# A change to a kernel

A Trainium2 kernel in raw Bass. Each change is traced through the code before it is run; then its result is given, and at the end why.

## The inputs

From the reference program:

~~~python
D_MODEL = 1024
BATCH = 1
SEQ = 1024
DEPTH = 2
DEC_BATCH = 8
DEC_SEQ = 1
PAST_LEN = 256
PAGE_SIZE = 128
N_A_LAYERS = DEPTH // 2
N_B_LAYERS = DEPTH - N_A_LAYERS
HG_HEADS = 8
HG_DK = D_MODEL // HG_HEADS
HG_DV = D_MODEL // HG_HEADS
CHUNK = 64
DA_HEADS = 4
DA_HEAD_DIM = D_MODEL // (2 * DA_HEADS)
Q_BLOCK = 128
N_BUCKETS = 32
MAX_DISTANCE = 128
D_FF = ((-(-8 * D_MODEL // 3)) + 255) // 256 * 256
EPS = 1e-6
kernel_name = 'yoco_hgrn2_diffattn_decode_step'
_drawn_inputs = setup_inputs
def setup_inputs(seed: int = 0) -> dict:
    key = jax.random.key(seed)
    ks = jax.random.split(key, 26)
    n_pages = PAST_LEN // PAGE_SIZE
    n_used = DEC_BATCH * n_pages
    n_pool = n_used + max(1, n_used // 4)
    f32 = jnp.float32
    def nrm(k, shape, scale):
        return jax.random.normal(k, shape, f32) * scale
    def gain(k, shape):
        return 1.0 + 0.02 * jax.random.normal(k, shape, f32)
    kv_shape = (n_pool, PAGE_SIZE, DA_HEADS, 2 * DA_HEAD_DIM)
    page_table = jax.random.permutation(ks[5], n_pool)[:n_used].reshape(DEC_BATCH, n_pages).astype(jnp.int32)
    return {
        'x_prompt': nrm(ks[0], (BATCH, SEQ, D_MODEL), 1.0),
        'x_sample': nrm(ks[1], (DEC_BATCH, DEC_SEQ, D_MODEL), 1.0),
        'cache_k': nrm(ks[2], kv_shape, 1.0),
        'cache_v': nrm(ks[3], kv_shape, 1.0),
        'state_hgrn': nrm(ks[4], (N_A_LAYERS, DEC_BATCH, HG_HEADS, HG_DK, HG_DV), 0.3),
        'page_table': page_table,
        'w_in_a': nrm(ks[6], (N_A_LAYERS, D_MODEL, 4 * D_MODEL), D_MODEL ** -0.5),
        'lower_bound': nrm(ks[7], (N_A_LAYERS + 1, D_MODEL), 0.1),
        'gnorm_a': gain(ks[8], (N_A_LAYERS, D_MODEL)),
        'w_out_a': nrm(ks[9], (N_A_LAYERS, D_MODEL, D_MODEL), D_MODEL ** -0.5),
        'w_q_b': nrm(ks[10], (N_B_LAYERS, D_MODEL, D_MODEL), D_MODEL ** -0.5),
        'lambda_q1': nrm(ks[11], (N_B_LAYERS, DA_HEAD_DIM), 0.1),
        'lambda_k1': nrm(ks[12], (N_B_LAYERS, DA_HEAD_DIM), 0.1),
        'lambda_q2': nrm(ks[13], (N_B_LAYERS, DA_HEAD_DIM), 0.1),
        'lambda_k2': nrm(ks[14], (N_B_LAYERS, DA_HEAD_DIM), 0.1),
        'subln_b': gain(ks[15], (N_B_LAYERS, 2 * DA_HEAD_DIM)),
        'w_out_b': nrm(ks[16], (N_B_LAYERS, D_MODEL, D_MODEL), D_MODEL ** -0.5),
        'kv_norm': gain(ks[17], (D_MODEL,)),
        'w_kv': nrm(ks[18], (D_MODEL, 2 * D_MODEL), D_MODEL ** -0.5),
        'rel_bias': nrm(ks[19], (N_BUCKETS, DA_HEADS), 0.5),
        'norm_mix': gain(ks[20], (DEPTH, D_MODEL)),
        'norm_ffn': gain(ks[21], (DEPTH, D_MODEL)),
        'w_gate_up': nrm(ks[22], (DEPTH, D_MODEL, 2 * D_FF), D_MODEL ** -0.5),
        'w_down': nrm(ks[23], (DEPTH, D_FF, D_MODEL), D_FF ** -0.5),
        'norm_final': gain(ks[24], (D_MODEL,)),
    }
def setup_inputs(seed=0):
    import zlib
    import numpy as np
    out = dict(_drawn_inputs(seed))
    spreads = {}
    factors = {'gnorm_a': 4.17,
     'lambda_q2': 64.0,
     'lambda_k2': 29.721,
     'subln_b': 28.805,
     'kv_norm': 2.875,
     'norm_ffn': 2.76,
     'norm_final': 7.886,
     'lambda_q1': 2.81}
    for name, (base, spread) in spreads.items():
        noise = np.random.default_rng([zlib.crc32(name.encode()), seed]).standard_normal(out[name].shape)
        drawn = base * np.exp(spread * noise) if base else spread * noise
        out[name] = __import__('jax').numpy.asarray(drawn.astype(out[name].dtype))
    for name, factor in factors.items():
        out[name] = (out[name] * factor).astype(out[name].dtype)
    return out
~~~

## The kernel

This version passes the check below. Parts that the changes do not touch are left out, as marked.

~~~python
import math
from contextlib import ExitStack
import numpy as np
import concourse.bass as bass
from concourse import mybir
F32 = mybir.dt.float32
F32R = mybir.dt.float32r
BF16 = mybir.dt.bfloat16
I32 = mybir.dt.int32
ALU = mybir.AluOpType
ACT = mybir.ActivationFunctionType
AX = mybir.AxisListType.X
P = 128
D = 1024
C = D // P
SEQ = 1024
NB = SEQ // P
DEC = 8
T = SEQ + DEC
# ... lines 20 to 25 left out
AH = 4
# ... lines 27 to 30 left out
EPS = 1e-6
# ... lines 32 to 52 left out
def build(nc, i, o):
    ctx = ExitStack()
    with ctx:
        base = (nc.sbuf_base + 63) // 64 * 64
        cursor = [base]
        def at(name, shape, dt, offset):
            return nc.alloc_sbuf_tensor_at(name, shape, dt, offset=offset)
        def place(name, shape, dt=F32):
            size = int(np.prod(shape[1:])) * (2 if dt == BF16 else 4)
            t = at(name, shape, dt, cursor[0])
            cursor[0] += (size + 31) // 32 * 32
            return t
        x_at = cursor[0]
        X = place("resid", [P, C, T])
        xh_at = cursor[0]
# ... lines 68 to 73 left out
        WH = [place(f"w_hi{s}", [P, SLAB], F32R) for s in range(2)]
        WL = [place(f"w_lo{s}", [P, SLAB], F32R) for s in range(2)]
        rs_at = cursor[0]
        RS = place("rstd", [P, T])
        ident = place("ident", [P, P])
        ones = place("ones", [P, P])
        CT = place("vectors", [P, 80])
        lbv = place("lower_bound_cols", [P, C])
        oml = place("one_minus_lb", [P, C])
        tmp8 = place("tmp8", [P, 3 * C])
        lam = place("lam", [P, 8])
        epst = place("eps_col", [P, 1])
# ... lines 86 to 91 stand in the diff
        FS = place("f_s", [P, DEC])
        DL = place("chunk_decay", [P, NB])
        PT = place("page_ids", [1, DEC * NPG], I32)
        arena = (cursor[0] + 63) // 64 * 64
        assert arena + 65536 <= nc.sbuf_usable_end, (arena, nc.sbuf_usable_end)
        PS = ctx.enter_context(nc.psum_tensor("ps", [P, 8, 512], F32))
        x_spill = nc.dram_tensor("x_spill", (P, C * T), F32, kind="Internal").ap()
        o_spill = nc.dram_tensor("o_spill", (P, C * T), F32, kind="Internal").ap()
        dist_rows = nc.dram_tensor("dist_rows", (AH, 384), F32, kind="Internal").ap()
        IO_BEFORE = (NB + 1, NB)
        def sem(name):
            return ctx.enter_context(nc.semaphore(name))
# ... lines 104 to 177 left out
        at_s_full = sem("at_s_full")
        at_av_full = sem("at_av_full")
        at_turned = sem("at_turned")
        at_ot_turned = sem("at_ot_turned")
        rel_in = sem("rel_in")
        rel_ready = sem("rel_ready")
        dist_full = sem("dist_full")
        bias_ready = sem("bias_ready")
        at_logits = sem("at_logits")
        at_a = sem("at_a")
# ... lines 188 to 202 stand in the diff
        d_prod = sem("d_prod")
        d_a = sem("d_a")
        d_diag = sem("d_diag")
        d_o = sem("d_o")
# ... lines 207 to 244 left out
        OPENED = 1
# ... lines 246 to 254 left out
        S_K = S_F0 + 3 * NPAIR
        S_V, S_Q, S_WOB, S_F1 = S_K + 4, S_K + 8, S_K + 12, S_K + 16
# ... lines 257 to 293 left out
        KT = part("k_feat", [P, C, SEQ])
        VTOK = part("v_rows", [P, NB, D])
        SF = at("kv_chunk", [P, T], F32, x_at)
        TKS = at("k_rows", [P, NB, P], F32, x_at + T * 4)
        TSS = at("kv_rows_sample", [DEC, P], F32, x_at + T * 4 + 4096)
        QA = at("q_all", [P, C, T], F32, x_at)
# ... lines 300 to 307 stand in the diff
        DR = at("dist_vals", [AH, 384], F32, xh_at + 4352)
        KPG = [[at(f"k_page{s}{g}", [P, D], F32, arena + (2 * s + g) * 4096) for g in range(2)] for s in range(2)]
        VPG = [[at(f"v_page{s}{g}", [P, D], F32, arena + (4 + 2 * s + g) * 4096) for g in range(2)] for s in range(2)]
        KPT = [at(f"k_page_feat{g}", [P, C, P], F32, arena + (8 + g) * 4096) for g in range(2)]
# ... lines 312 to 329 left out
        YT = [at(f"y_rows{s}", [P, D], F32, xh_at + s * 4096) for s in range(2)]
        YS = at("y_rows_sample", [DEC, D], F32, xh_at + 8192)
# ... lines 332 to 337 left out
            return NORMS.index(ph)
        def whole_before(ph):
            return C * len([x for x in SCALINGS[:SCALINGS.index(ph)] if x not in ("woa", "wob")])
        def hi_before(ph):
# ... lines 342 to 347 stand in the diff
            eng.drain().then_inc(phase_done, 1)
            eng.wait_ge(phase_done, phases_through(name))
        @block.sync
        def _(sp):
            def slab(n, parts):
                sp.wait_ge(w_split, n + OPENED)
                for dst, src in parts:
                    sp.dma_start(dst, src).then_inc(w_staged, 16)
# ... lines 356 to 365 stand in the diff
                gu = i["w_gate_up"][l].rearrange("(k p) n -> p k n", p=P)
                dn = i["w_down"][l].rearrange("(j k p) n -> j p k n", k=2, p=P)
                def gate_up(n, c):
                    slab(n, [(st8[:, :, u, :], gu[:, :, bass.ds(c * P + u * DFF, P)]) for u in range(2)])
                def down(n, j):
                    slab(n, [(wd_st[:, u:u + 1, :], dn[bass.ds(j, 1), :, u:u + 1, :].squeeze(0))
                             for u in range(2)])
                gate_up(n0, 0)
                gate_up(n0 + 1, 1)
                with sp.Fori(0, NPAIR - 1) as j:
                    gate_up(j * 3 + n0 + 2, j * 2 + 2)
                    gate_up(j * 3 + n0 + 3, j * 2 + 3)
                    down(j * 3 + n0 + 4, j)
                down(n0 + 3 * NPAIR - 1, NPAIR - 1)
            x_rows = i["x_prompt"].rearrange("a (b p) d -> (a b) p d", p=P)
            for b in range(NB):
                sp.dma_start(xs[:, b, :], x_rows[b]).then_inc(chunk_in[b], 16)
            sp.dma_start(xss[:], i["x_sample"].rearrange("b a d -> (b a) d")).then_inc(xs_in, 16)
            with sp.Fori(0, HEADS) as h:
                for s in range(2):
                    slab(h * 2 + s, [(st8[:, :, u, :], w_in[:, :, bass.ds(h * P + (2 * s + u) * D, P)])
                                     for u in range(2)])
            square(S_WOA, 4, i["w_out_a"][0])
# ... lines 389 to 394 stand in the diff
            def pages(cache, dst, signal, j, s):
                for g in range(NPG):
                    pid = sp.value_load(PT[0:1, bass.ds(j * 4 + 2 * s + g, 1)], min_val=0,
                                        max_val=i["cache_k"].shape[0] - 1)
                    sp.dma_start(dst[s][g][:], cache[bass.ds(pid, 1)].squeeze(0)).then_inc(signal[s], 16)
            sp.wait_ge(pt_in, 16)
# ... lines 401 to 404 left out
            with sp.Fori(1, DEC // 2) as j:
                for s in range(2):
                    sp.wait_ge(pg_turned, j * 4 + (2 * s - 2))
                    pages(kc, KPG, k_page_in, j, s)
            with sp.Fori(1, DEC // 2) as j:
# ... lines 410 to 416 stand in the diff
                sp.wait_ge(io_copied[0], IO_BEFORE[0] + b + 1)
                sp.wait_ge(io_copied[1], IO_BEFORE[1] + b + 1)
                sp.dma_start(y_rows[b], YT[b % 2][:]).then_inc(y_out[b % 2], 16)
            sp.wait_ge(io_copied[0], IO_BEFORE[0] + NB + 1)
            sp.dma_start(o["y_sample"].rearrange("b a d -> (b a) d"), YS[:]).then_inc(y_out[0], 16)
            sp.wait_ge(y_out[0], 16 * (NB // 2 + 1))
            sp.wait_ge(y_out[1], 16 * NB // 2)
        @block.gpsimd
        def _(pool):
# ... lines 426 to 449 left out
            g.memset(stat[:], 0.0).then_inc(consts, 1)
            def split(n, s):
                pool.wait_ge(w_staged, n * 32 + 32)
                pool.wait_ge(w_used, n + 1)
                g.tensor_tensor(WH[s][:], WST[:], ones[:, 0:1].to_broadcast([P, SLAB]), ALU.mult).then_inc(w_hi, 1)
                pool.wait_ge(w_hi, n + 1)
                g.tensor_tensor(WL[s][:], WST[:], WH[s][:], ALU.subtract).then_inc(w_split, 1)
            def hg_gate(h):
                pool.wait_ge(hg_on, h)
                pool.wait_ge(hg_g_ready, h)
                g.tensor_tensor(O[:], O[:], G[:], ALU.mult).then_inc(hg_head_done, 1)
            def hg_head(h, first):
# ... lines 462 to 465 left out
                g.tensor_tensor(Q, RAW[:, 0, :], ones[:, 0:1].to_broadcast([P, T]), ALU.mult).then_inc(hg_q_ready, 1)
# ... lines 467 to 471 left out
                g.tensor_tensor(QE[:], Q[:, 0:SEQ], EB[:], ALU.mult).then_inc(hg_qe_ready, 1)
                pool.wait_ge(hg_nl_exp, h + 1)
                pool.wait_ge(hg_k_ready, h + 1)
                g.tensor_tensor(E[:, NL, :], E[:, NL, :], K[:, 0:SEQ], ALU.mult).then_inc(hg_nl_ready, 1)
                pool.wait_ge(hg_fs_ready, h + 1)
                pool.wait_ge(s0_in, h * 16 + 16)
                g.tensor_tensor(S0[:], S0[:], FS[:].unsqueeze(2).to_broadcast([P, DEC, P]), ALU.mult).then_inc(hg_s0f, 1)
# ... lines 479 to 496 left out
        def _(pe):
# ... lines 498 to 527 left out
            def projection(ph, n0, count):
                base = groups_before(ph)
                with pe.Fori(0, count // 2) as j:
                    pe.wait_ge(w_split, j * 2 + n0 + 1 + OPENED)
                    pe.wait_ge(proj_free, j * 12 + (base + 6))
                    first_slab(ph, n0 % 2, proj_full, j * 12 + base + OPENED)
                    pe.wait_ge(w_split, j * 2 + n0 + 2 + OPENED)
                    for m in range(2):
                        for t in range(NT):
                            pe.wait_ge(proj_free, j * 12 + (base + 6 + 3 * m + t + 1))
                            group((n0 + 1) % 2, m, t, 3 * m + t).then_inc(proj_full, 1)
# ... lines 539 to 608 left out
            pe.matmul(PS[:, 6, 0:2], ones[:], lam[:, 6:8], start=True, stop=True).then_inc(lam_full, 1)
# ... lines 610 to 634 left out
            def hg_turn_k(h, c):
                pe.wait_ge(hg_kt_ready, h * 8 + c + OPENED)
                pe.transpose(PS[:, 5, 0:P], E[:, NL, c * P:(c + 1) * P], ident[:]).then_inc(hg_klt_full, 1)
# ... lines 638 to 705 left out
            def kv(ph, n0):
                base, before = groups_before(ph), 0 if ph == "k" else 3 * C
                with pe.Fori(0, 2) as j:
                    for s in range(2):
                        pe.wait_ge(w_split, j * 2 + n0 + s + 1 + OPENED)
                        for m in range(2):
# ... lines 712 to 715 left out
                            for t in range(NT):
# ... lines 717 to 719 left out
                                group((n0 + s) % 2, m, t, t).then_inc(proj_full, 1)
# ... lines 721 to 724 left out
                            for b in range(NB):
                                last = pe.transpose(PS[:, 3 + b // 4, (b % 4) * P:(b % 4 + 1) * P], SF[:, b * P:(b + 1) * P], ident[:])
                                if b % 4 == 3:
                                    last.then_inc(chunk_turned, 1)
                            pe.transpose(PS[0:DEC, 5, 0:P], SF[:, SEQ:T], ident[:]).then_inc(chunk_turned, 1)
# ... lines 730 to 732 left out
            projection("q", S_Q, 4)
            barrier(pe, "q")
            pe.wait_ge(rel_in, 32)
            pe.wait_ge(rel_ready, 1)
# ... lines 737 to 778 stand in the diff
                    pe.wait_ge(k_page_in[s], j * 32 + 32)
                    for g in range(NPG):
                        pe.wait_ge(pg_copied, j * 4 + 2 * s + g + OPENED)
                        for m in range(C):
                            last = pe.transpose(PS[:, m // 4, (m % 4) * P:(m % 4 + 1) * P],
                                                KPG[s][g][:, m * P:(m + 1) * P], ident[:])
                        last.then_inc(pg_turned, 1)
                        pe.wait_ge(pg_copied, j * 4 + 2 * s + g + 1 + OPENED)
                        for m in range(C):
                            col = g * 64 + (m % 2) * 32 + (m // 2) * 8 + s
                            last = pe.matmul(PS[:, 2, bass.ds(j * 2 + col, 1)], KPT[g][:, m, :],
                                             QA[:, m, bass.ds(j * 2 + (SEQ + s), 1)], start=True, stop=True)
# ... lines 791 to 839 left out
        def _(act):
# ... lines 841 to 847 left out
            for name, r, n in rows:
                src = bass.AP(i[name].tensor, 0, [[P, n], [1, P]])
                act.dma_start(RS[r:r + n, 0:P], src).then_inc(vec_in, 16)
            act.dma_start(PT[:], bass.AP(i["page_table"].tensor, 0, [[DEC * NPG, 1], [1, DEC * NPG]])).then_inc(pt_in, 16)
            act.dma_start(c31[:], bass.AP(i["rel_bias"].tensor, (NBUCKET - 1) * AH, [[0, P], [1, AH]])).then_inc(c31_in, 16)
            for b in range(NB):
                act.wait_ge(io_full[0], b + 1)
                a.copy(X[:, 0:4, b * P:(b + 1) * P], PS[:, 0, :].rearrange("p (c n) -> p c n", c=4)).then_inc(io_copied[0], 1)
            act.wait_ge(io_full[0], NB + 1)
            a.copy(X[:, :, SEQ:T], PS[:, 0, 0:64].rearrange("p (c n) -> p c n", c=C)).then_inc(io_copied[0], 1)
            act.wait_ge(lb_diff, 1)
            a.activation(tmp8[:, 0:8], tmp8[:, 0:8], ACT.Exp)
            a.activation(tmp8[:, 16:24], tmp8[:, 16:24], ACT.Exp).then_inc(lb_exp, 1)
            act.wait_ge(lam_full, 1)
            a.activation(lam[:, 0:2], PS[:, 6, 0:2], ACT.Exp).then_inc(lam_exp, 1)
            barrier(act, "loaded")
            def norm(ph):
# ... lines 865 to 867 left out
                a.activation(rs3, PS[:, 0:NT, 0:TS], ACT.Ln, bias=epst[:], scale=1.0 / D).then_inc(norm_ln, 1)
                act.wait_ge(norm_ln, nth(ph) + 1)
                a.activation(RS[:], RS[:], ACT.Exp, scale=-0.5).then_inc(norm_rs, 1)
            def square_projection(ph):
                with act.Fori(0, C) as m:
                    act.wait_ge(proj_free, m * 3 + (groups_before(ph) + 9))
                    a.activation(SQ[:, bass.ds(m, 1), :], X[:, bass.ds(m, 1), :], ACT.Square).then_inc(norm_sq, 1)
            def square_ffn(ph):
                F = 0 if ph == "f0" else 2 * NPAIR
                with act.Fori(0, C) as m:
                    act.wait_ge(ffn_down_free, m * 3 + (F * 12 + 24 * (NPAIR - 1) + 5))
                    a.activation(XH32[:, bass.ds(m, 1), :], X[:, bass.ds(m, 1), :], ACT.Square).then_inc(norm_sq, 1)
            def split_hi(ph):
                for c in range(C):
                    act.wait_ge(whole_ready, whole_before(ph) + c + 1)
                    a.copy(XH[:, c, :], XL32[:, c, :]).then_inc(hi_ready, 1)
            def copy_projection(ph, count, dst):
                base = groups_before(ph)
                with act.Fori(0, count) as n:
                    for q in range(2 * NT):
                        m, t = q // NT, q % NT
                        act.wait_ge(proj_full, n * 6 + (base + q + 1) + OPENED)
                        a.copy(dst[:, bass.ds(n * 2 + m, 1), tile(t)], PS[:, q:q + 1, 0:TS]).then_inc(proj_free, 1)
            for c in range(C):
                a.activation(XH32[:, c, :], X[:, c, :], ACT.Square).then_inc(norm_sq, 1)
# ... lines 893 to 938 left out
            def hg_head(h, first, more):
# ... lines 940 to 951 left out
                a.activation(K, LN1[:], ACT.Exp, scale=-1.0).then_inc(hg_r_ready, 1)
# ... lines 953 to 957 left out
                a.activation(EB[:], B[:], ACT.Exp).then_inc(hg_eb_ready, 1)
                act.wait_ge(hg_nl_diff, h + 1)
                a.activation(E[:, NL, :], E[:, NL, :], ACT.Exp).then_inc(hg_nl_exp, 1)
                act.wait_ge(hg_logf_ready, h + 1)
                a.activation(FS[:], FS[:], ACT.Exp).then_inc(hg_fs_ready, 1)
                for l in range(NL):
# ... lines 964 to 966 left out
                    a.activation(el[:, :, 0, :], el[:, :, 0, :], ACT.Exp, scale=-1.0).then_inc(hg_eexp, 1)
# ... lines 968 to 979 left out
                a.copy(O[:, SEQ:T], PS[:, 6, 0:DEC]).then_inc(hg_o_copied, 1)
                act.wait_ge(hg_s1_ready, h * 8 + 8)
                act.dma_start(state_out[bass.ds(h, 1)].squeeze(0), S0[:]).then_inc(s1_out, 16)
                for c in range(NB):
# ... lines 984 to 988 left out
                    a.copy(O[:, c * P:(c + 1) * P], PS[:, 6, 0:P]).then_inc(hg_o_copied, 1)
# ... lines 990 to 994 left out
                act.dma_start(o["new_state_prompt"][0, 0][bass.ds(h, 1)].squeeze(0), ST[:]).then_inc(hg_state_out, 16)
                act.wait_ge(hg_o_copied, h * 9 + 9 + OPENED)
                a.activation(RS[:], O[:], ACT.Square).then_inc(hg_osq, 1)
# ... lines 998 to 1015 left out
            for c in range(C):
                act.wait_ge(chunk_in[c], 32)
                a.copy(XH[:, c, :], XL32[:, c, :]).then_inc(hi_ready, 1)
# ... lines 1019 to 1022 left out
            def ffn(ph):
                F = 0 if ph == "f0" else 2 * NPAIR
                def chunk(c, par, k, used):
# ... lines 1026 to 1030 left out
                    for t in range(NT):
                        act.wait_ge(ffn_prod, c * 3 + (F * 3 + t + 1))
                        a.copy(HH[par][:, k, tile(t)], HF[:, tile(t)]).then_inc(ffn_hh, 1)
# ... lines 1034 to 1046 left out
            def kv(ph, out_p, out_s):
# ... lines 1048 to 1050 left out
                with act.Fori(0, C) as m:
                    act.wait_ge(chunk_turned, m * 3 + done * 3 * C + OPENED)
                    act.wait_ge(chunk_kept, m + done * C + OPENED)
                    for t in range(NT):
                        act.wait_ge(proj_full, m * 3 + (base + t + 1) + OPENED)
                        a.copy(SF[:, tile(t)], PS[:, t, 0:TS]).then_inc(proj_free, 1)
                    act.wait_ge(proj_free, m * 3 + (base + 9))
                    if ph == "k":
                        a.copy(KT[:, bass.ds(m, 1), :], SF[:, 0:SEQ].unsqueeze(1))
                        a.copy(KS[:, bass.ds(m, 1), :], SF[:, SEQ:T].unsqueeze(1)).then_inc(chunk_kept, 1)
                    else:
                        a.copy(VSF[:, bass.ds(m, 1), :], SF[:, SEQ:T].unsqueeze(1)).then_inc(chunk_kept, 1)
                    act.wait_ge(rows_ready, m * 3 + (done * 3 * C + 3) + OPENED)
                    src = TKS[:] if ph == "k" else VTOK[:, :, bass.ds(m * P, P)]
                    act.dma_start(rows_p[:, :, bass.ds(m * P, P)], src).then_inc(rows_out, 16)
                    act.dma_start(rows_s[:, bass.ds(m * P, P)], TSS[:]).then_inc(rows_out, 16)
# ... lines 1067 to 1072 left out
            copy_projection("q", 4, QA)
            barrier(act, "q")
            act.dma_start(OH[:], i["distance_onehots"]).then_inc(rel_in, 16)
            act.dma_start(RBX[0:NBUCKET, :], i["rel_bias"]).then_inc(rel_in, 16)
            act.wait_ge(dist_ready, 1)
            act.dma_start(dist_rows, DR[:]).then_inc(bias_dma, 16)
# ... lines 1079 to 1126 stand in the diff
            with act.Fori(0, DEC) as b:
                for g in range(NPG):
                    act.wait_ge(pg_turned, b * 2 + g + 1)
                    act.wait_ge(pg_scored, b * 2 + OPENED)
                    for u in range(2):
                        last = a.copy(KPT[g][:, 4 * u:4 * u + 4, :], PS[:, u, :].rearrange("p (m n) -> p m n", m=4))
                    last.then_inc(pg_copied, 1)
            act.wait_ge(pg_scored, DEC * NPG + OPENED)
            a.copy(STS[:], PS[:, 2, 0:P].rearrange("p (g n) -> p g n", g=NPG)).then_inc(d_sts, 1)
            act.wait_ge(d_bias_full, 1)
            a.copy(DB[:], PS[0:64, 4, 0:PAST + 1]).then_inc(d_bias, 1)
            act.wait_ge(d_max, 1)
            a.activation(DLG[:], DLG[:], ACT.Exp, bias=DST[:, 0:1], accum_out=DST[:, 1:2]).then_inc(d_exp, 1)
            act.wait_ge(d_a_full, 1)
            a.copy(DAT[:], PS[:, 5, 0:P].rearrange("p (g n) -> p g n", g=NPG))
            a.copy(DAN[:], PS[:, 6, 0:64]).then_inc(d_at, 1)
            act.wait_ge(d_o, 1)
            a.activation(DSQ[:], DO[:], ACT.Square).then_inc(d_sq, 1)
            act.wait_ge(d_ss_full, 1)
            a.copy(DSQ[:].rearrange("p c b -> p (c b)"), PS[:, 3, 0:64]).then_inc(d_ss, 1)
            act.wait_ge(d_ss_sum, 1)
            a.activation(DRS[:], DRS[:], ACT.Ln, bias=epst[:], scale=1.0 / 256).then_inc(d_ln, 1)
            act.wait_ge(d_ln, 1)
            a.activation(DRS[:], DRS[:], ACT.Exp, scale=-0.5).then_inc(d_rstd, 1)
            barrier(act, "dattn")
            act.dma_start(X[:].rearrange("p c t -> p (c t)"), x_spill).then_inc(x_back, 16)
            for c in range(C):
                a.copy(XH[:, c, :], XL32[:, c, :]).then_inc(hi_ready, 1)
# ... lines 1155 to 1162 left out
            for b in range(NB):
# ... lines 1164 to 1166 left out
                a.copy(YT[b % 2][:, 0:512], PS[:, 4 + b % 2, :]).then_inc(io_copied[0], 1)
            act.wait_ge(ys_full, 1)
            a.copy(YS[:], PS[0:DEC, 0:2, :].rearrange("p u n -> p (u n)")).then_inc(io_copied[0], 1)
        @block.vector
        def _(dve):
# ... lines 1172 to 1183 left out
            v.tensor_tensor(lam[:, 7:8], CT[:, 76:77], CT[:, 77:78], ALU.mult).then_inc(lam_prod, 1)
# ... lines 1185 to 1200 left out
            def sum_chunk(ph, squares, c):
                dve.wait_ge(norm_sq, c + (nth(ph) * C + 1))
                dve.wait_ge(norm_acc, c + (nth(ph) * (C - 1) - 1))
                v.tensor_tensor(squares[:, 0:1, :], squares[:, 0:1, :], squares[:, bass.ds(c, 1), :] , ALU.add).then_inc(norm_acc, 1)
            def scale_split(ph, gain, split=True):
# ... lines 1206 to 1208 left out
                for c in range(C):
                    v.scalar_tensor_tensor(out=XL32[:, c, :], in0=X[:, c, :], scalar=vec(gain)[:, c:c + 1], in1=RS[:],
                                           op0=ALU.mult, op1=ALU.mult).then_inc(whole_ready, 1)
# ... lines 1212 to 1218 left out
            def residual_projection(ph, norm_ph):
                base = groups_before(ph)
                def add_chunk(n, m):
                    for t in range(NT):
                        q = NT * m + t
                        dve.wait_ge(proj_full, n * 6 + (base + q + 1) + OPENED)
                        v.tensor_tensor(X[:, bass.ds(n * 2 + m, 1), tile(t)], X[:, bass.ds(n * 2 + m, 1), tile(t)],
                                        PS[:, q:q + 1, 0:TS], ALU.add).then_inc(proj_free, 1)
# ... lines 1227 to 1237 left out
            def hg_norm(h):
                dve.wait_ge(hg_ors, h)
                v.scalar_tensor_tensor(out=O[:], in0=O[:], scalar=vec(G_GN)[:, bass.ds(h - 1, 1)], in1=RS[:],
                                       op0=ALU.mult, op1=ALU.mult).then_inc(hg_on, 1)
            def hg_mask(h, c):
                dve.wait_ge(hg_p_full, h * 8 + c + 1)
                dve.wait_ge(hg_s_ready, h * 8 + c + OPENED)
                v.tensor_tensor(M[:].rearrange("p l n -> p (l n)"), PS[:, 3:5, :].rearrange("p u n -> p (u n)"),
                                mask[:].rearrange("p l n -> p (l n)"), ALU.mult).then_inc(hg_masked, 1)
            def hg_sum(h, c):
                dve.wait_ge(hg_masked, h * 8 + c + 1 + OPENED)
                dve.wait_ge(hg_o_full, h * 9 + (c if c > 1 else 0) + OPENED)
                v.tensor_reduce(S[c % 2][:], M[:].rearrange("p l n -> p n l"), AX, ALU.add).then_inc(hg_s_ready, 1)
# ... lines 1251 to 1260 left out
            def hg_sample(h, b):
                dve.wait_ge(hg_vb_full, h + 1)
                dve.wait_ge(hg_s0f, h + 1)
                v.scalar_tensor_tensor(out=S0[:, b, :], in0=PS[:, 3 + b // 4, (b % 4) * P:(b % 4 + 1) * P],
                                       scalar=K[:, SEQ + b:SEQ + b + 1], in1=S0[:, b, :], op0=ALU.mult,
                                       op1=ALU.add).then_inc(hg_s1_ready, 1)
# ... lines 1267 to 1269 left out
            def hg_head(h, first, more):
                dve.wait_ge(hg_vb_full, h)
                dve.wait_ge(hg_free, h * 12 + 15)
                v.tensor_copy(VS[:], RAW[:, 2, SEQ:T]).then_inc(hg_vs_ready, 1)
                dve.wait_ge(hg_lns_ready, h + 1)
                v.tensor_tensor(LG[:], LN2[:, 0:SEQ], LN1[:, 0:SEQ], ALU.subtract)
                v.tensor_tensor(FS[:], LN2[:, SEQ:T], LN1[:, SEQ:T], ALU.subtract).then_inc(hg_logf_ready, 1)
                dve.wait_ge(hg_logf_ready, h + 1)
                dve.wait_ge(hg_nl_diff, h)
                for c in range(NB):
                    cs = slice(c * P, (c + 1) * P)
                    v.tensor_tensor_scan(B[:, cs], ones[:], LG[:, cs], 0.0, ALU.mult, ALU.add).then_inc(hg_b_ready, 1)
                dve.wait_ge(hg_b_ready, h * 8 + 8)
                for l, bs in enumerate(LEVELS):
                    if l == 5:
                        dve.wait_ge(hg_r_ready, h + 1)
                        v.scalar_tensor_tensor(out=K, in0=RAW[:, 1, :], scalar=oml[:, bass.ds(h, 1)], in1=K,
                                               op0=ALU.mult, op1=ALU.mult).then_inc(hg_k_ready, 1)
# ... lines 1288 to 1297 left out
                for l, bs in enumerate(LEVELS):
# ... lines 1299 to 1304 left out
                    v.tensor_tensor(el, el, kq, ALU.mult).then_inc(hg_e_ready, 1)
# ... lines 1306 to 1333 left out
            def ffn(ph):
                F = 0 if ph == "f0" else 2 * NPAIR
                def chunk(c, par, k, used):
                    for t in range(NT):
# ... lines 1338 to 1340 left out
                        v.tensor_tensor(HF[:, tile(t)], SIL[:, tile(t)], PS[:, 3 + t, 0:TS], ALU.mult).then_inc(ffn_prod, 1)
# ... lines 1342 to 1346 left out
                def add_pair(p, norm_ph=None):
                    dve.wait_ge(ffn_down_free, p * 24 + (F * 12 + 2))
                    for m in range(C):
                        for t in range(NT):
                            q = 3 * m + t
                            dve.wait_ge(ffn_down_full, p * 24 + (F * 12 + q + 1) + OPENED)
                            v.tensor_tensor(X[:, m, tile(t)], X[:, m, tile(t)], PS[:, 6 + q % 2, 0:TS],
                                            ALU.add).then_inc(ffn_down_free, 1)
# ... lines 1355 to 1386 left out
            dve.wait_ge(dist_full, 1)
            v.tensor_copy(DR[:], PS[0:AH, 0, 0:384]).then_inc(dist_ready, 1)
            dve.wait_ge(bias_dma, 32)
            v.tensor_copy(BT[:], HK[:, :, ::-1]).then_inc(bias_ready, 1)
# ... lines 1391 to 1401 stand in the diff
                    last = v.scalar_tensor_tensor(out=PB[n % 2][:, c, near:width], in0=both[:, c, near:width], scalar=SCALE,
                                                  in1=BT[:, bass.ds(h, 1), 256 - (width - near):256].squeeze(1),
# ... lines 1404 to 1428 stand in the diff
            for c in range(2):
                last = v.tensor_tensor(DPR[:].rearrange("p (c h b) -> p c h b", c=2, h=AH)[:, c],
                                       rows(QA[:, :, SEQ:T], c), rows(KS[:], c), ALU.mult)
            last.then_inc(d_prod, 1)
# ... lines 1433 to 1435 left out
            for c in range(2):
                last = v.tensor_copy(DRX[:, c], DRB[:].unsqueeze(2).to_broadcast([NBUCKET + 1, AH, DEC]))
            last.then_inc(d_rel, 1)
            step(v.tensor_copy(DST[32:64, 3:4], lam[32:64, 3:4]))
# ... lines 1440 to 1443 left out
            v.tensor_reduce(DST[:, 0:1], DLG[:], AX, ALU.max, negate=True).then_inc(d_max, 1)
            dve.wait_ge(d_exp, 1)
            step(v.reciprocal(DST[:, 2:3], DST[:, 1:2]))
            v.tensor_scalar(DLG[:], DLG[:], DST[:, 2:3], DST[:, 3:4], ALU.mult, ALU.mult).then_inc(d_weights, 1)
            dve.wait_ge(d_weights, 1)
            v.tensor_scalar(DDG[:], ident[0:64, 0:64], DLG[:, PAST:PAST + 1], None, ALU.mult).then_inc(d_diag, 1)
            dve.wait_ge(d_at, 1)
            v.tensor_tensor(DAS[:], DAT[:, :, 0:32], DAT[:, :, 32:64], ALU.add)
            v.tensor_tensor(DANS[:], DAN[:, 0:32], DAN[:, 32:64], ALU.add).then_inc(d_a, 1)
# ... lines 1453 to 1458 left out
            v.tensor_tensor(DO[:].rearrange("p c b -> p (c b)"), DT1[:].rearrange("p c b -> p (c b)"), PS[:, 7, 0:64],
                            ALU.add).then_inc(d_o, 1)
            dve.wait_ge(d_ss, 1)
            v.tensor_tensor(DRS[:], rows(DSQ[:], 0), rows(DSQ[:], 1), ALU.add).then_inc(d_ss_sum, 1)
# ... lines 1463 to 1503 left out
~~~

## The check

Each version is built for the chip and then run in the instruction-level simulator with its race detector on. The run must end, and the outputs must be finite and agree with the reference within bounds. A version can fail by a data race, a semaphore race, a deadlock, NaN or inf, wrong values, a read of memory that it has not written, or a refusal by the build. The simulator fills memory that was never written with NaN and refuses most reads of bytes that still belong to an earlier tile. The race detector takes semaphore waits and drains, with what follows from them, as order. Queue order serves between TensorE's matmuls and transposes, except in the row-tile case below; on another engine it does not order a compute instruction's write after an earlier compute instruction's read, whatever the distance. It also counts as data races, when nothing orders them, two engines on one PSUM bank and 32-partition quadrant, reads included; two matmuls from different row tiles of one tiling mode into one bank and quadrant; and two Pool instructions in which different Q7 cores both read or both write the same 16 partitions, the cores being counted from each operand's start partition. A wait on an engine's compute instruction covers its earlier compute instructions. Most reads of SBUF or PSUM bytes last written under another tensor's name are refused, padding included.

## Change 1, to the kernel above

~~~diff
--- before.py
+++ after.py
@@ -86,6 +86,9 @@
         lnt = place("ln_table", [P, 1])
         c31 = place("far_bias", [P, AH])
         stat = place("stats", [P, 2, 8])
+        s0e = place("eps_s0_squared", [P, AH, NB])
+        ms = place("mean_square", [P, NB])
+        rfac = place("row_factor", [P, NB])
         KS = place("k_sample", [P, C, DEC])
         VSF = place("v_sample", [P, C, DEC])
         VS = place("v_s", [P, DEC])
@@ -188,15 +191,17 @@
         at_at = sem("at_at")
         at_ot = sem("at_ot")
         at_o = sem("at_o")
-        at_qh = sem("at_qh")
+        at_qb = sem("at_qb")
         c31_in = sem("c31_in")
         dist_ready = sem("dist_ready")
         bias_dma = sem("bias_dma")
         at_max = sem("at_max")
         at_exp = sem("at_exp")
         at_recip = sem("at_recip")
-        at_p0 = sem("at_p0")
-        at_rms = sem("at_rms")
+        at_ms = sem("at_ms")
+        at_var = sem("at_var")
+        at_ln = sem("at_ln")
+        at_scaled = sem("at_scaled")
         at_rstd = sem("at_rstd")
         at_f1 = sem("at_f1")
         d_bias = sem("d_bias")
@@ -300,8 +305,10 @@
         PB = [at(f"probs{s}", [P, 2, SEQ], F32, xh_at + s * 8192) for s in range(2)]
         BT = at("near_bias", [P, AH, 256], F32, xh_at + 16384)
         AT = at("a_tok", [P, NB, P], F32, xh_at + 20480)
-        QH = at("q_head", [P, 2, SEQ], F32, xh_at + 24576)
-        OT = at("o_tok", [P, 2, 256], F32, rs_at)
+        QB = [at(f"q_block{s}", [P, 2, P], F32, xh_at + 24576 + s * 1024) for s in range(2)]
+        OT = ([at(f"o_tok{n}", [P, 256], F32, xh_at + 26624 + n * 1024) for n in range(6)]
+              + [at(f"o_tok{n}", [P, 256], F32, rs_at + (n - 6) * 1024) for n in (6, 7)])
+        OSQ = at("o_square", [P, 256], F32, rs_at + 2048)
         HK = at("hankel", [P, AH, 256], F32, xh_at + 8192)
         OH = at("onehots", [NBUCKET + 1, 384 + PAST + 1], F32, xh_at)
         RBX = at("rel_rows", [NBUCKET + 1, AH], F32, xh_at + 4096)
@@ -342,6 +349,9 @@
             return C * SCALINGS.index(ph)
         def groups_before(ph):
             return 2 * C * NT // 2 * PROJECTIONS.index(ph)
+        AT_LATE = [(), (0, 1)] + [(n,) for n in range(2, NB)]
+        def at_item(h, n, ahead):
+            return h + (n + ahead) // NB, (n + ahead) % NB
         def phases_through(name):
             return 3 * (PHASES.index(name) + 1)
         def barrier(eng, name):
@@ -356,10 +366,10 @@
             st8 = WST[:].rearrange("p (k m n) -> p k m n", k=C, m=2)
             w_in = i["w_in_a"][0].rearrange("(k p) n -> p k n", p=P)
             wd_st = WST[:].rearrange("p (k n) -> p k n", k=2)
-            def square(n0, count, wmat):
+            def square(n0, count, wmat, start=0):
                 src = wmat.rearrange("(k p) n -> p k n", p=P)
                 st = WST[:].rearrange("p (k n) -> p k n", k=C)
-                with sp.Fori(0, count) as j:
+                with sp.Fori(start, count) as j:
                     slab(j + n0, [(st[:, 4 * u:4 * u + 4, :], src[:, 4 * u:4 * u + 4, bass.ds(j * 256, 256)])
                                   for u in range(2)])
             def ffn(n0, l):
@@ -389,6 +399,7 @@
             ffn(S_F0, 0)
             square(S_K, 8, i["w_kv"])
             square(S_Q, 4, i["w_q_b"][0])
+            square(S_WOB, 1, i["w_out_b"][0])
             sp.wait_ge(phase_done, phases_through("attn"))
             kc = i["cache_k"].rearrange("n t h d -> n t (h d)")
             vc = i["cache_v"].rearrange("n t h d -> n t (h d)")
@@ -410,7 +421,7 @@
                 for s in range(2):
                     sp.wait_ge(pv_full, j * 2 + (s - 1))
                     pages(vc, VPG, v_page_in, j, s)
-            square(S_WOB, 4, i["w_out_b"][0])
+            square(S_WOB, 4, i["w_out_b"][0], start=1)
             ffn(S_F1, 1)
             y_rows = o["y_prompt"].rearrange("a (b p) d -> (a b) p d", p=P)
             for b in range(NB):
@@ -737,42 +748,52 @@
             pe.matmul(PS[0:AH, 0, 0:384], RBX[:], OH[:, 0:384], start=True, stop=True).then_inc(dist_full, 1)
             pe.wait_ge(bias_ready, 1)
             def at_scores(h, n):
+                pe.wait_ge(at_qb, h * 8 + n + 1)
                 pe.wait_ge(at_logits, h * 8 + n + OPENED)
                 width = (n + 1) * P
                 for c in range(2):
                     for k0 in range(0, width, 512):
                         k1 = min(width, k0 + 512)
-                        last = pe.matmul(PS[:, 2 * c + k0 // 512, 0:k1 - k0], QH[:, c, n * P:(n + 1) * P],
+                        last = pe.matmul(PS[:, 2 * c + k0 // 512, 0:k1 - k0], QB[n % 2][:, c, :],
                                          KT[:, bass.ds(h * 2 + c, 1), k0:k1].squeeze(1), start=True, stop=True)
                 last.then_inc(at_s_full, 1)
-            def at_values(h, n):
+            def at_turn_weights(h, n):
                 pe.wait_ge(at_a, h * 8 + n + 1)
                 pe.wait_ge(at_at, h * 8 + n + OPENED)
                 for j in range(n + 1):
                     last = pe.transpose(PS[:, 4 + j // 4, (j % 4) * P:(j % 4 + 1) * P], PB[n % 2][:, 0, j * P:(j + 1) * P], ident[:])
                 last.then_inc(at_turned, 1)
+            def at_values(h, n):
                 pe.wait_ge(at_at, h * 8 + n + 1 + OPENED)
                 pe.wait_ge(at_ot, h * 8 + n + OPENED)
                 for j in range(n + 1):
                     last = pe.matmul(PS[:, 6, 0:256], AT[:, j, :], VTOK[:, j, bass.ds(h * 256, 256)],
                                      start=(j == 0), stop=(j == n))
                 last.then_inc(at_av_full, 1)
-            def at_turn(h, n):
-                pe.wait_ge(at_ot, h * 8 + n + 1 + OPENED)
+            def at_turn_rows(h, n):
+                pe.wait_ge(at_scaled, h * 8 + n + 1)
                 pe.wait_ge(at_o, h * 8 + n + OPENED)
                 for c in range(2):
-                    last = pe.transpose(PS[:, 7, c * P:(c + 1) * P], OT[:, n % 2, c * P:(c + 1) * P], ident[:])
+                    last = pe.transpose(PS[:, 7, c * P:(c + 1) * P], OT[n][:, c * P:(c + 1) * P], ident[:])
                 last.then_inc(at_ot_turned, 1)
-            with pe.Fori(0, AH) as h:
-                pe.wait_ge(at_qh, h + 1)
-                at_scores(h, 0)
+            def at_head(h, first, last):
                 for n in range(NB):
-                    if n + 1 < NB:
-                        at_scores(h, n + 1)
-                    at_values(h, n)
-                    if n:
-                        at_turn(h, n - 1)
-                at_turn(h, NB - 1)
+                    if not (last and n == NB - 1):
+                        at_scores(*at_item(h, n, 1))
+                    if not (first and n == 0):
+                        at_values(*at_item(h, n, -1))
+                    at_turn_weights(h, n)
+                    if not first:
+                        for m in AT_LATE[n]:
+                            at_turn_rows(h - 1, m)
+            at_scores(0, 0)
+            at_head(0, True, False)
+            with pe.Fori(1, AH - 1) as h:
+                at_head(h, False, False)
+            at_head(AH - 1, False, True)
+            at_values(AH - 1, NB - 1)
+            for n in range(NB):
+                at_turn_rows(AH - 1, n)
             barrier(pe, "attn")
             with pe.Fori(0, DEC // 2) as j:
                 for s in range(2):
@@ -1079,48 +1100,63 @@
             act.wait_ge(bias_dma, 16)
             act.dma_start(HK[:], bass.AP(dist_rows.tensor, 0, [[1, P], [384, AH], [1, 256]])).then_inc(bias_dma, 16)
             act.wait_ge(bias_ready, 1)
-            def at_softmax(h, n):
-                width = (n + 1) * P
+            def at_query(h, n):
+                act.wait_ge(at_s_full, h * 8 + n - 1 + OPENED)
+                a.copy(QB[n % 2][:], QA[:, bass.ds(h * 2, 2), n * P:(n + 1) * P]).then_inc(at_qb, 1)
+            def at_exps(h, n):
                 act.wait_ge(at_max, h * 8 + n + 1)
                 for c in range(2):
-                    last = a.activation(PB[n % 2][:, c, 0:width], PB[n % 2][:, c, 0:width], ACT.Exp,
+                    last = a.activation(PB[n % 2][:, c, 0:(n + 1) * P], PB[n % 2][:, c, 0:(n + 1) * P], ACT.Exp,
                                         bias=stat[:, n % 2, c:c + 1], accum_out=stat[:, n % 2, 2 + c:3 + c])
                 last.then_inc(at_exp, 1)
-                act.wait_ge(at_recip, h * 8 + n + 1)
-                a.activation(PB[n % 2][:, 0, 0:width], PB[n % 2][:, 0, 0:width], ACT.Copy,
-                             scale=stat[:, n % 2, 4:5]).then_inc(at_p0, 1)
-            def at_values(h, n):
+            def at_copy_weights(h, n):
                 act.wait_ge(at_turned, h * 8 + n + 1 + OPENED)
                 act.wait_ge(at_av_full, h * 8 + n + OPENED)
                 for u in range(n // 4 + 1):
                     k = min(4, n + 1 - 4 * u)
                     last = a.copy(AT[:, 4 * u:4 * u + k, :], PS[:, 4 + u, 0:k * P].rearrange("p (b n) -> p b n", b=k))
                 last.then_inc(at_at, 1)
-                act.wait_ge(at_av_full, h * 8 + n + 1 + OPENED)
-                act.wait_ge(at_ot, h * 8 + n + OPENED)
-                st = stat[:, n % 2, 6:7]
-                a.activation(RS[:, 512:768], PS[:, 6, 0:256], ACT.Square, accum_out=st).then_inc(at_rms, 1)
-                act.wait_ge(at_rms, (h * 8 + n) * 2 + 1)
-                a.activation(st, st, ACT.Ln, bias=epst[:], scale=1.0 / 256).then_inc(at_rms, 1)
-                act.wait_ge(at_rms, (h * 8 + n) * 2 + 2)
-                a.activation(st, st, ACT.Exp, scale=-0.5).then_inc(at_rstd, 1)
+            def at_square(h, n):
+                act.wait_ge(at_ot, h * 8 + n + 1 + OPENED)
+                act.wait_ge(at_var, h)
+                a.activation(OSQ[:], OT[n][:], ACT.Square, scale=1.0 / 16,
+                             accum_out=ms[:, n:n + 1]).then_inc(at_ms, 1)
+            def at_factor(h):
+                act.wait_ge(at_var, h)
+                a.activation(rfac[:], rfac[:], ACT.Ln).then_inc(at_ln, 1)
+                act.wait_ge(at_ln, h)
+                a.activation(rfac[:], rfac[:], ACT.Exp, scale=-0.5).then_inc(at_rstd, 1)
             def at_gain(h, n):
                 act.wait_ge(at_ot_turned, h * 8 + n + 1 + OPENED)
                 for c in range(2):
                     last = a.activation(XL32[:, bass.ds(h * 2 + c, 1), n * P:(n + 1) * P],
                                         PS[:, 7, c * P:(c + 1) * P].unsqueeze(1), ACT.Copy, scale=lam[:, 4 + c:5 + c])
                 last.then_inc(at_o, 1)
-            with act.Fori(0, AH) as h:
-                act.wait_ge(at_s_full, h * 8 + OPENED)
-                a.copy(QH[:], QA[:, bass.ds(h * 2, 2), 0:SEQ]).then_inc(at_qh, 1)
-                at_softmax(h, 0)
+            def at_head(h, first, last):
                 for n in range(NB):
-                    if n + 1 < NB:
-                        at_softmax(h, n + 1)
-                    at_values(h, n)
-                    if n:
-                        at_gain(h, n - 1)
-                at_gain(h, NB - 1)
+                    if not first and n == 1:
+                        at_factor(h)
+                    if not (last and n == NB - 1):
+                        at_exps(*at_item(h, n, 1))
+                    if not (last and n >= NB - 2):
+                        at_query(*at_item(h, n, 2))
+                    if not (first and n == 0):
+                        at_square(*at_item(h, n, -1))
+                    at_copy_weights(h, n)
+                    if not first:
+                        for m in AT_LATE[n]:
+                            at_gain(h - 1, m)
+            at_query(0, 0)
+            at_query(0, 1)
+            at_exps(0, 0)
+            at_head(0, True, False)
+            with act.Fori(1, AH - 1) as h:
+                at_head(h, False, False)
+            at_head(AH - 1, False, True)
+            at_square(AH - 1, NB - 1)
+            at_factor(AH)
+            for n in range(NB):
+                at_gain(AH - 1, n)
             barrier(act, "attn")
             act.dma_start(DOH[:], i["distance_onehots"][:, 384:384 + PAST + 1]).then_inc(rel_in, 16)
             act.dma_start(DRB[0:NBUCKET, :], i["rel_bias"]).then_inc(rel_in, 16)
@@ -1391,11 +1427,10 @@
             dve.wait_ge(bias_ready, 1)
             dve.wait_ge(c31_in, 16)
             both = PS[:, 0:4, :].rearrange("p (c b) n -> p c (b n)", c=2)
-            def at_softmax(h, n):
+            def at_logit(h, n):
                 width, near = (n + 1) * P, max(0, (n - 1) * P)
-                st = stat[:, n % 2, :]
                 dve.wait_ge(at_s_full, h * 8 + n + 1 + OPENED)
-                dve.wait_ge(at_turned, h * 8 + max(0, n - 1) + OPENED)
+                dve.wait_ge(at_turned, h * 8 + n - 1 + OPENED)
                 if near:
                     v.tensor_scalar(PB[n % 2][:, :, 0:near], both[:, :, 0:near], SCALE, c31[:, bass.ds(h, 1)], ALU.mult, ALU.add)
                 for c in range(2):
@@ -1404,25 +1439,53 @@
                                                   op0=ALU.mult, op1=ALU.add)
                 last.then_inc(at_logits, 1)
                 dve.wait_ge(at_logits, h * 8 + n + 1 + OPENED)
-                v.tensor_reduce(st[:, 0:2], PB[n % 2][:, :, 0:width], AX, ALU.max, negate=True).then_inc(at_max, 1)
+                v.tensor_reduce(stat[:, n % 2, 0:2], PB[n % 2][:, :, 0:width], AX, ALU.max, negate=True).then_inc(at_max, 1)
+            def at_weights(h, n):
+                st = stat[:, n % 2, :]
                 dve.wait_ge(at_exp, h * 8 + n + 1)
-                v.reciprocal(st[:, 4:6], st[:, 2:4]).then_inc(at_recip, 1)
+                v.reciprocal(st[:, 4:5], st[:, 3:4]).then_inc(at_recip, 1)
+                v.tensor_scalar(s0e[:, bass.ds(h, 1), n:n + 1].squeeze(1), st[:, 2:3], st[:, 2:3], EPS, ALU.mult, ALU.mult)
                 dve.wait_ge(at_recip, h * 8 + n + 1)
-                v.tensor_scalar(st[:, 5:6], st[:, 5:6], lam[:, 3:4], None, ALU.mult).then_inc(at_f1, 1)
+                v.tensor_scalar(st[:, 5:6], st[:, 4:5], st[:, 2:3], lam[:, 3:4], ALU.mult, ALU.mult).then_inc(at_f1, 1)
                 dve.wait_ge(at_f1, h * 8 + n + 1)
-                dve.wait_ge(at_p0, h * 8 + n + 1)
-                v.scalar_tensor_tensor(out=PB[n % 2][:, 0, 0:width], in0=PB[n % 2][:, 1, 0:width], scalar=st[:, 5:6],
-                                       in1=PB[n % 2][:, 0, 0:width], op0=ALU.mult, op1=ALU.add).then_inc(at_a, 1)
-            def at_values(h, n):
-                dve.wait_ge(at_rstd, h * 8 + n + 1)
-                dve.wait_ge(at_ot_turned, h * 8 + max(0, n - 1) + OPENED)
-                v.tensor_scalar(OT[:, n % 2, :], PS[:, 6, 0:256], stat[:, n % 2, 6:7], None, ALU.mult).then_inc(at_ot, 1)
-            with dve.Fori(0, AH) as h:
-                at_softmax(h, 0)
+                v.scalar_tensor_tensor(out=PB[n % 2][:, 0, 0:(n + 1) * P], in0=PB[n % 2][:, 1, 0:(n + 1) * P],
+                                       scalar=st[:, 5:6], in1=PB[n % 2][:, 0, 0:(n + 1) * P], op0=ALU.mult,
+                                       op1=ALU.add).then_inc(at_a, 1)
+            def at_rows(h, n, turned):
+                dve.wait_ge(at_av_full, h * 8 + n + 1 + OPENED)
+                if turned:
+                    dve.wait_ge(at_ot_turned, (h - 1) * 8 + n + 1 + OPENED)
+                v.tensor_copy(OT[n][:], PS[:, 6, 0:256]).then_inc(at_ot, 1)
+            def at_variance(h):
+                dve.wait_ge(at_ms, h * 8)
+                v.tensor_tensor(rfac[:], ms[:], s0e[:, bass.ds(h - 1, 1), :].squeeze(1), ALU.add).then_inc(at_var, 1)
+            def at_scale(h, n):
+                dve.wait_ge(at_rstd, h + 1)
+                v.tensor_scalar(OT[n][:], OT[n][:], rfac[:, n:n + 1], None, ALU.mult).then_inc(at_scaled, 1)
+            def at_head(h, first, last, rows_turned):
                 for n in range(NB):
-                    if n + 1 < NB:
-                        at_softmax(h, n + 1)
-                    at_values(h, n)
+                    if not (last and n == NB - 1):
+                        at_logit(*at_item(h, n, 1))
+                    if not (first and n == 0):
+                        at_rows(*at_item(h, n, -1), turned=rows_turned[n > 0])
+                    if not first and n == 0:
+                        at_variance(h)
+                    if not (last and n == NB - 1):
+                        at_weights(*at_item(h, n, 1))
+                    if not first:
+                        for m in AT_LATE[n]:
+                            at_scale(h - 1, m)
+            at_logit(0, 0)
+            at_weights(0, 0)
+            at_head(0, True, False, (False, False))
+            at_head(1, False, False, (False, True))
+            with dve.Fori(2, AH - 1) as h:
+                at_head(h, False, False, (True, True))
+            at_head(AH - 1, False, True, (True, True))
+            at_rows(AH - 1, NB - 1, turned=True)
+            at_variance(AH)
+            for n in range(NB):
+                at_scale(AH - 1, n)
             barrier(dve, "attn")
             def rows(ap, c):
                 return ap.rearrange("p (h c) b -> p c h b", c=2)[:, c]
~~~

### Trace

1. The diff, hunk by hunk.
 - SBUF gains `s0e` (128 bytes a partition), `ms` (32) and `rfac` (32).
 - Semaphores: `at_qh`, `at_p0` and `at_rms` go; `at_qb`, `at_ms`, `at_var`, `at_ln` and `at_scaled` come.
 - `QH` becomes two `QB` slots at xh_at+24576. `OT` becomes eight tiles, six from xh_at+26624 and two at rs_at. `OSQ` sits at rs_at+2048.
 - `AT_LATE` and `at_item` set the new schedule.
 - The sync queue stages the first `S_WOB` slab before the attention phase ends; the later call starts at 1.
 - TensorE: scores run one item ahead, values one behind, and row transposes of head h-1 run inside head h.
 - ScalarE: per-block query copies, squares into `ms`, one Ln/Exp pair per head on `rfac`, late gains.
 - VectorE: raw rows copied to `OT`, variance per head, late scaling in place.

2. Space and names. Growth is 192 bytes and the total cannot be formed, since placements are left out. The six tiles end at 26624 + 6×1024 = 32768, the same end as the old `QH` (24576 + 8192). `OSQ` ends at rs_at+3072, inside the 4128 bytes of `RS`. `OT[n]` is written by `v.tensor_copy(OT[n][:], PS[:, 6, 0:256])` before any read, and `QB` by `a.copy(QB[n % 2][:], ...)`. `tensor_copy` takes one PSUM input, which the Trainium skill's PSUM page allows VectorE. Closed.

3. Slab order. Does the early `square(S_WOB, 1, ...)` repeat a slab? It issues slab S_WOB+0; the later loop issues j = 1, 2, 3. Numbering stays continuous: 0, 1, 2, 3. Where `WST` lies and how the Pool loop consumes the slabs are left out, so no finding is drawn from them.

4. Query slots. `at_query(h, n)` waits `at_s_full >= h*8 + n - 1 + OPENED`. For (0,0) that is 0, for (0,1) it is 1, for (0,2) it is 2, meaning item 0 has been scored. Item 2 overwrites slot 0, last read by item 0. TensorE waits `at_qb >= h*8 + n + 1`. Closed.

5. Probability slots and statistics. `at_logit(0,2)` writes `PB[0]` after `at_turned >= 2`, so item 0 has been transposed. That transpose waited `at_a`, which follows item 0's last read of `stat[:, 0, 5:6]`; a same-engine rewrite by item 2 is therefore ordered through TensorE. Item 2's exponentials wait `at_max`, which follows item 0's `at_f1`; that covers the `s0e` instruction reading column 2. Closed.

6. PSUM. Banks 0 to 3 are rewritten after `at_logits`, banks 4 and 5 after `at_at`, bank 6 after `at_ot`, bank 7 after `at_o`. For item (0,1), `at_values` waits `at_ot >= 2`, so row 0 has been copied out. The two-engine bank rule of the Trainium skill's PSUM page is met here.

7. Head 0. `at_head(0, True, False, (False, False))` on VectorE: trip 0 does `at_logit(0,1)` and `at_weights(0,1)`. Trip 1 does `at_logit(0,2)`, `at_rows(0,0, False)` and `at_weights(0,2)`. Trip 7 does `at_logit(1,0)`, `at_rows(0,6)` and `at_weights(1,0)`. TensorE trip 7: `at_scores(1,0)`, `at_values(0,6)`, `at_turn_weights(0,7)`. ScalarE trip 7: `at_exps(1,0)`, `at_query(1,1)`, `at_square(0,6)`, `at_copy_weights(0,7)`. Scores lead logits, logits lead exponentials, weights lead transposes. It runs through.

8. Head 1, trip 0. VectorE: `at_logit(1,1)`; `at_rows(0,7)` with `rows_turned[False]`, False, so no turned wait; `at_variance(1)`, waiting `at_ms >= 8`. ScalarE's `at_square(0,7)` waits `at_ot >= 7 + 1 + 1 = 9`, met by the eighth row, and supplies the eighth `at_ms`. But ScalarE first runs `at_exps(1,1)`, waiting `at_max >= 10`; `at_logit(1,1)` supplies it. Variance runs, then `at_weights(1,1)`. `AT_LATE[0]` is empty. Closed.

9. Head 1, trip 1, in VectorE's program order. `at_logit(1,2)` comes first. Then `at_item(1, 1, -1)` gives (1, 0), and `rows_turned[1 > 0]` of `(False, True)` is True. So `at_rows(1, 0, turned=True)` runs `dve.wait_ge(at_ot_turned, (h - 1) * 8 + n + 1 + OPENED)`, which is 0 + 0 + 1 + 1 = 2. Only after it come `at_weights(1,2)` and the scaling for `AT_LATE[1]` = (0, 1).
 Which instruction takes `at_ot_turned` to 2? The only printed increment is `last.then_inc(at_ot_turned, 1)` in `at_turn_rows`. The opening value is 1: `at_gain` for item (0,0) waits for 2, its own transpose being the first. No `at_turn_rows` ran in head 0 (`if not first`).

10. The other side. The first `at_turn_rows` is (0,0), in TensorE's head 1, trip 1, after `at_scores(1,2)`, `at_values(1,0)` and `at_turn_weights(1,1)`. It begins `pe.wait_ge(at_scaled, h * 8 + n + 1)` = 1. The only increment of `at_scaled` is in `at_scale`, on VectorE. The first call is `at_scale(0, 0)`, in the loop over `AT_LATE[1]` at the end of head 1, trip 1.
 That call stands after `at_rows(1, 0)` in the same queue. VectorE waits for TensorE's transpose of (0,0); TensorE waits for the scaling that VectorE has not reached. The Trainium skill's PSUM page states that the VectorE queue is strict FIFO, so the scale cannot pass the waiting copy.

11. Can a third engine break the ring? ScalarE in trip 1 runs `at_factor(1)` and raises `at_rstd` to 1, which does not touch `at_scaled`. It then runs `at_exps(1,2)` and `at_query(1,3)` and reaches `at_square(1,0)`, waiting `at_ot >= 8 + 0 + 1 + 1 = 10`. That is the very increment VectorE has not issued. Sync waits on `phase_done` for "attn". Nothing else supplies the counts.

12. Is later indexing the same? Trip 2 would need the row (0,1) turned, and its scale is issued in trip 1; trip 3 needs (0,2), scaled in trip 2. So only row 0 of each head is caught, but head 1 cannot get past it. A race on `rfac` between heads was also suspected: `at_variance(2)` follows `at_rows(1,7)`, whose turned wait is 9, covering the last scale of head 0. That closes.

13. Weighing. Steps 2 to 8 leave head 0 without a fault in the printed lines. Steps 9 to 11 give a wait cycle certain on every schedule in head 1, trip 1: `at_ot_turned >= 2` on VectorE against `at_scaled >= 1` on TensorE, with the scale queued behind the wait. The forecast is a deadlock in prompt attention.

Verdict before the run: it deadlocks (chance of passing: 3 in 100).

### Result

The version deadlocked.

~~~text
DeadlockException: Deadlock detected!
simulate(): machine quiescent with 12 timeline(s) still parked — deadlock:
  Core 0: DVE waits for PE, PE waits for DVE.
  The program has branches, so an instruction said to be still to come may never run.
  Core 0: DVE is stuck at I-12856 (TensorCopy, kernel.py:1458): at_ot_turned (Sem177) is 1 and must be >= 2. PE I-6118 (Matmult, kernel.py:777) would add 1, but comes 2 instructions after I-6116, where PE is stuck; 23 more instructions would add to it.
  Core 0: PE is stuck at I-6116 (EventSemaphore, just before kernel.py:777): at_scaled (Sem197) is 0 and must be >= 1. DVE I-12865 (TensorScalarPtr, kernel.py:1464) would add 1, but comes 5 instructions after I-12856, where DVE is stuck; 31 more instructions would add to it.
  Core 0: ACT is stuck at I-10553 (EventSemaphore, just before kerne
~~~

## Trying a fix

Steps 9 and 10 found it: I-12856 is the copy in `at_rows(1, 0)`, holding at `at_ot_turned` 1 of 2; I-6116 is the `at_scaled` wait of `at_turn_rows(0, 0)`, at 0 of 1; I-12865 is the scale queued behind that copy. The ACT line is cut.

~~~diff
--- before.py
+++ after.py
@@ -1467,4 +1467,7 @@
                     if not (last and n == NB - 1):
                         at_logit(*at_item(h, n, 1))
+                    if not first:
+                        for m in AT_LATE[n]:
+                            at_scale(h - 1, m)
                     if not (first and n == 0):
                         at_rows(*at_item(h, n, -1), turned=rows_turned[n > 0])
@@ -1473,7 +1476,4 @@
                     if not (last and n == NB - 1):
                         at_weights(*at_item(h, n, 1))
-                    if not first:
-                        for m in AT_LATE[n]:
-                            at_scale(h - 1, m)
             at_logit(0, 0)
             at_weights(0, 0)
~~~

The scales of rows 0 and 1 now precede `at_rows(h, 0)`. They need only `at_rstd`, raised by `at_factor(h)` at the start of ScalarE's trip 1, after trip 0's variance. TensorE can then turn row 0 and release the copy. Counts and space stay the same, and `rfac` is still reread before the next variance. The remaining risk is a fault in left-out lines, such as the early `S_WOB` slab, hidden until now. Chance of passing: 85 in 100.

The patched version passed the check.

The patched version passed, so the run confirms that the cycle is gone in the simulator; it was not run on a chip. The patch cures the fault and keeps the turned wait that guards `OT[n]`. It gives up issuing `at_weights` ahead of the late scales: in trip 1 those weights now stand behind the `at_rstd` wait, though the exponentials that they need already followed `at_factor(h)` on ScalarE. Moving only the scale of row 0 would also answer the code, though no run tried that.

## Why change 1 failed

The deciding rule is in-order issue together with the code's wait counts: what a wait needs must not depend on work queued behind it on the same engine.

Before the change, one VectorE instruction copied and scaled a row into `OT`, and the turned wait counted a row written two items earlier, or one item earlier at row 0 of a later head, so its transpose never needed later VectorE work.

A chip would hang too: the Trainium skill's page on debugging hangs lists unsatisfiable semaphore waits as a cause. Not run on a chip.

The trace in hindsight. The forecast of the trace was right, by the real cause. Steps 9 and 10 decided it; step 11 correctly found no third engine to break the ring, ScalarE needing `at_ot` at 10 with 9 reached.

Step 12 has one false phrase, "only row 0 of each head is caught": head 0 runs with `(False, False)`, so its `at_rows` calls carry no turned wait, and the cycle belongs to the row 0 copies of heads 1 to 3. Its trip numbers and its turned wait of 9 at `at_rows(1,7)` recompute correctly.

Step 3 drew no finding where the lines about `WST` were left out; the patched version passed with the early slab unaltered, which settles that doubt in the simulator. No second fault showed.

To carry over. When work is deferred across iterations and its buffer is reused by a copy on the same in-order queue, check that the instruction starting the old contents' chain of consumers is issued before the copy's wait, at every iteration where that wait is active, the first included.
